# A change to a kernel

A Trainium2 kernel in raw Bass. Each change is traced through the code before it is run; then its result is given, and at the end why.

## The inputs

From the reference program:

~~~python
D_MODEL = 1024
BATCH = 1
SEQ = 2048
DEPTH = 1
DEC_BATCH = 8
DEC_SEQ = 16
PAST_LEN = 128
CHUNK = 64
D_CONV = 512
CONV_WIDTH = 31
D_SG = 512
SG_HEADS = 4
SG_HEAD_DIM = D_SG // SG_HEADS
SG_CHUNK = 128
D_MIX = D_CONV + D_SG
N_MEM = 256
X_HEADS = 4
X_HEAD_DIM = D_MODEL // X_HEADS
N_GROUPS = 4
EXPERTS_PER_GROUP = 8
N_EXPERTS = N_GROUPS * EXPERTS_PER_GROUP
TOP_K = 2
D_EXPERT = 512
MOE_BLOCK = 128
EPS = 1e-6
kernel_name = "hybrid_conv_sgmlp_memxattn_hmoe_stream_step"
~~~

The reference program's inputs, by name, type and shape:

~~~text
x_prompt: float32 [1, 2048, 1024]
x_sample: float32 [8, 16, 1024]
mem_prompt: float32 [1, 256, 1024]
state_conv: float32 [1, 8, 30, 512]
cache_mem_k: float32 [1, 8, 256, 4, 256]
cache_mem_v: float32 [1, 8, 256, 4, 256]
g_mix: float32 [1, 1024]
w_in: float32 [1, 1024, 2048]
conv_w: float32 [1, 31, 512]
conv_b: float32 [1, 512]
ln_conv_g: float32 [1, 512]
ln_conv_b: float32 [1, 512]
ln_v_g: float32 [1, 512]
ln_v_b: float32 [1, 512]
w_sg: float32 [1, 4, 128, 128]
b_sg: float32 [1, 4, 128]
w_out: float32 [1, 1024, 1024]
g_mem: float32 [1, 1024]
w_mk: float32 [1, 1024, 1024]
w_mv: float32 [1, 1024, 1024]
g_xattn: float32 [1, 1024]
w_xq: float32 [1, 1024, 1024]
w_xo: float32 [1, 1024, 1024]
g_ffn: float32 [1, 1024]
w_router_group: float32 [1, 1024, 4]
b_router_group: float32 [1, 4]
w_router_expert: float32 [1, 4, 1024, 8]
b_router_expert: float32 [1, 4, 8]
w_expert_gate: float32 [1, 32, 1024, 512]
w_expert_up: float32 [1, 32, 1024, 512]
w_expert_down: float32 [1, 32, 512, 1024]
g_final: float32 [1024]
~~~

## The kernel

This version passes the check below. Parts that the changes do not touch are left out, as marked.

~~~python
from contextlib import ExitStack, contextmanager
import numpy as np
import concourse.bass as bass
from concourse import mybir
F32 = mybir.dt.float32
I32 = mybir.dt.int32
U32 = mybir.dt.uint32
ALU = mybir.AluOpType
ACT = mybir.ActivationFunctionType
X = mybir.AxisListType.X
P = 128
D = 1024
KD = D // P
NT = 17
PT = 16
SEQS, SLEN = 8, 16
DC = 512
CG = DC // P
TAPS = 31
# ... lines 20 to 23 left out
NG, EPG, NE = 4, 8, 32
DE = 512
KE = DE // P
TOK = NT * P
# ... lines 28 to 30 left out
HALF = P // LANES
EPL = NE // LANES
REG = CAP + P
EARLY = 11
STEPS_MIN = PAIRS // P
LAST = 4
QUAD = 32
QUADS = P // QUAD
# ... lines 39 to 41 left out
EXPERT_COLS = 3 * 4096
# ... lines 43 to 48 left out
        self.v, self.half, self.par = v, half, par
    def at(self, k):
        par = (self.par + k) % 2
        return Tile(self.v + k, self.half + (self.par + k - par) // 2, par)
    def exists(self, n=NT):
        return not isinstance(self.v, int) or 0 <= self.v < n
def fixed(v):
    return Tile(v, v // 2, v % 2)
def need(eng, sem, value):
    if isinstance(value, int) and value <= 0:
        return
    eng.wait_ge(sem, value)
# ... lines 61 to 69 left out
def build(nc, I, O):
# ... lines 71 to 86 left out
    with top:
        def alloc(stack):
            def sb(name, shape, dt=F32):
                return stack.enter_context(nc.sbuf_tensor(name, shape, dt))
# ... lines 91 to 98 left out
        sb, _, sem = alloc(top)
# ... lines 100 to 102 left out
        h3_d = nc.dram_tensor("h3_scratch", [TOK + P, D], F32, kind="Internal").ap()
# ... lines 104 to 107 left out
        ident = sb("ident", [P, P])
# ... lines 109 to 129 left out
        def settle(eng):
            eng.sem_inc(settled[eng], 1)
# ... lines 132 to 160 left out
        def load_split(sp, dst, src, signal, width=D):
# ... lines 162 to 166 left out
        def turn_split(dve, dst, src):
            return dve.transpose(dst.rearrange("p k (b r) -> p b k r", r=QUAD), src.rearrange("p (b a k) -> p b k a", b=QUADS, a=QUAD))
        def row(dram, t):
            return dram[bass.ds(t.v, 1), :, :].rearrange("a p d -> (a p) d")
        with one_stage() as st:
# ... lines 172 to 177 left out
            hT = [spare[1 + i].rearrange("p (k n) -> p k n", k=KD) for i in range(2)]
# ... lines 179 to 217 left out
            pst = pb("a_pst", [P, 4, P])
            psx = pb("a_psx", [P, CG, P])
# ... lines 220 to 235 left out
            with nc.Block() as block:
# ... lines 237 to 551 left out
                def _(dve):
                    def conv(pair_half, first, taps):
                        base = pair_half * (4 * TAPS) + first * TAPS
# ... lines 555 to 571 left out
                    def conv_sample(taps):
                        base = (PT // 2) * 4 * TAPS
# ... lines 574 to 713 left out
                def _(pe):
                    def turn_first():
                        pe.wait_ge(S["normed"], 1)
                        for k in range(KD):
                            last = pe.transpose((pst if k < 4 else psy)[:, k % 4, :], xn[:].rearrange("p (j k) -> p k j", k=KD)[:, k, :], ident[:])
                            if k % 4 == 3:
                                last.then_inc(S["turned"], 1)
                    def turn_x(t, half):
                        pe.wait_ge(S["normed"], t.v + 1)
                        if t.v == 1 and half == 0:
                            pe.wait_ge(S["first_half"], 1)
                        need(pe, S["hT_done"], 2 * t.v + half)
                        for j in range(4):
                            k = 4 * half + j
                            last = pe.transpose(pst[:, j, :], xn[:].rearrange("p (j k) -> p k j", k=KD)[:, k, :], ident[:])
                        last.then_inc(S["turned"], 1)
# ... lines 730 to 898 left out
        with one_stage() as st:
# ... lines 900 to 906 left out
            pst = [pb(f"q_pst{i}", [P, 8, P]) for i in range(2)]
# ... lines 908 to 910 left out
            with nc.Block() as block:
# ... lines 912 to 954 left out
                def _(dve):
# ... lines 956 to 967 left out
                    dve.tensor_copy(qT[:], pst[1][:]).then_inc(S["t_done"], 1)
# ... lines 969 to 1041 left out
        with one_stage() as st:
# ... lines 1043 to 1058 left out
            S = {n: sem("s_" + n) for n in ("zeroed q_only ka_psum kb_psum ka_done kb_done s_psum o_psum o_done oT_psum max_done nb_done "
                                            "exp_done rc_done prob_done pT_psum pT_done oT_done h2T_done").split()}
            x1n_here = [sem(f"s_x1n_here{i}") for i in range(2)]
            with nc.Block() as block:
                @block.sync
                def _(sp):
# ... lines 1065 to 1072 left out
                    sp.wait_ge(S["s_psum"], 2)
                    for i in range(4, SEQS):
                        load_cache(sp, "cache_mem_v", i, late[i % 4], value_here[i])
                    sp.wait_ge(x1n_here[0], 16 * QUADS)
# ... lines 1077 to 1086 left out
                def _(act):
# ... lines 1088 to 1091 left out
                    for i in range(SEQS):
                        act.wait_ge(S["ka_psum"], i + 1)
                        if i >= 4:
                            act.wait_ge(S["s_psum"], 1)
                        act.activation(KTs[i % 4][:, :, 0:P], psa[:], ACT.Copy).then_inc(S["ka_done"], 1)
# ... lines 1097 to 1104 left out
                    act.activation(o_tok[:, 0:512], pso[:, 0:512], ACT.Copy).then_inc(S["o_done"], 1)
                    act.wait_ge(S["oT_psum"], 1)
                    act.activation(qT[:], psa[:], ACT.Copy).then_inc(S["oT_done"], 1)
                @block.vector
                def _(dve):
                    dve.wait_ge(S["zeroed"], 1)
                    spread(dve.tensor_copy, qT[:], 1, "q_only")
                    for i in range(SEQS):
                        if i == 1:
                            dve.wait_ge(x1n_here[1], 16 * QUADS)
                            turn_split(dve, h2T[1][:], x1n[1][:]).then_inc(S["h2T_done"], 1)
                        dve.wait_ge(S["kb_psum"], i + 1)
                        if i >= 4:
                            dve.wait_ge(S["s_psum"], 1)
                        dve.tensor_copy(KTs[i % 4][:, :, P:2 * P], psb[:]).then_inc(S["kb_done"], 1)
                    dve.wait_ge(S["s_psum"], 2)
                    dve.tensor_reduce(mx[:], pss[:], X, ALU.max).then_inc(S["max_done"], 1)
                    dve.wait_ge(S["max_done"], 1)
                    dve.tensor_scalar(nb[:], mx[:], -SCALE, None, ALU.mult).then_inc(S["nb_done"], 1)
# ... lines 1124 to 1126 left out
                    dve.tensor_tensor(prob[:], prob[:], rc[:].unsqueeze(2).to_broadcast([P, HEADS, NMEM]), ALU.mult).then_inc(S["prob_done"], 1)
# ... lines 1128 to 1132 left out
                def _(pe):
# ... lines 1134 to 1143 left out
                    def scores(u):
# ... lines 1145 to 1152 left out
                        last.then_inc(S["s_psum"], 1)
# ... lines 1154 to 1191 left out
                    for c in range(8):
                        last = pe.transpose(psa[:, c, :], o_tok[:, P * c:P * c + P], ident[:])
                    last.then_inc(S["oT_psum"], 1)
                    next_scores(12, 4)
        def load_part(eng, e, base, n, r):
            name, k, here = (("w_expert_gate", KD, gate_here), ("w_expert_up", KD, up_here), ("w_expert_down", KE, down_here))[n]
            need(eng, here, 16 * r)
            if not isinstance(r, int):
# ... lines 1200 to 1206 stand in the diff
            x2 = [sb(f"r_x2{i}", [P, D]) for i in range(2)]
            h3 = [sb(f"r_h3{i}", [P, D]) for i in range(2)]
            h3T = sb("r_h3T", [P, KD, P])
            h3s = sb("r_h3s", [P, D])
            gf = sb("r_gffn", [P, D])
# ... lines 1212 to 1254 left out
            pst = pb("r_pst", [P, KD, P])
            pss = pss_r
            psx = pb("r_psx", [P, D])
# ... lines 1258 to 1277 left out
            steps_row = sb("p_steps_row", [1, 4, NS], I32)
            loads_row = sb("p_loads_row", [1, 3, NE], I32)
            count = sb("p_count", [1, 1], I32)
            most = sb("p_most", [1, 1])
# ... lines 1282 to 1288 stand in the diff
            sg = x1r[1][:, 0:DE]
            hb = x1r[1][:, DE:2 * DE]
            hT = x1r[0][:, 0:KE * P].rearrange("p (k n) -> p k n", k=KE)
# ... lines 1292 to 1299 left out
            oidx = [sb(f"f_oidx{i}", [P, 1], I32) for i in range(2)]
            sidx = sb("f_sidx", [P, 1], I32)
# ... lines 1302 to 1306 left out
            psh = psr[:].rearrange("p (j n) -> p j n", j=4)
            psh_hi = psu[:, 256:512].rearrange("p (j n) -> p j n", j=2)
            ups = [psu[:, 0:256], psk[:, 0:256]]
            names = ("consts iotas squares1 eps1 rstd1 h2T_done s_psum max_done nb_done exp_done rc_done prob_done "
# ... lines 1311 to 1316 left out
            x2_out = [sem(f"r_x2_out{i}") for i in range(2)]
            h3_out = [sem(f"r_h3_out{i}") for i in range(2)]
            probs_here = sem("r_probs_here")
# ... lines 1320 to 1326 stand in the diff
            xr_here = [sem(f"f_xr_here{i}") for i in range(2)]
            out_out = [sem(f"f_out_out{i}") for i in range(2)]
            pair_here = [sem(f"e_pair_here{i}") for i in range(2)]
            spair_here = [sem(f"e_spair_here{i}") for i in range(2)]
            x_here = [sem(f"e_x_here{i}") for i in range(2)]
            y_out = [sem(f"e_y_out{i}") for i in range(2)]
            def count_pairs(eng):
                eng.wait_ge(T["count_known"], 1)
                return eng.value_load(count[0:1, 0:1], min_val=(STEPS_MIN + 1 - LAST) // 2, max_val=(STEPS_MAX + 1 - LAST) // 2)
            def expert_steps(eng, pairs, work):
                for t in range(1, 4):
                    work(fixed(t))
# ... lines 1339 to 1349 left out
            with nc.Block() as block:
                @block.sync
                def _(sp):
# ... lines 1353 to 1361 left out
                    def store_h3(i):
                        sp.wait_ge(S["h3_done"], i + 1)
                        sp.dma_start(h3_d[P * i + P:P * i + 2 * P, :], h3[i % 2][:]).then_inc(h3_out[i % 2], 16)
# ... lines 1365 to 1378 left out
                    for s in range(NT + 1):
# ... lines 1380 to 1392 left out
                        if s == NT - 1:
                            sp.wait_ge(S["s_psum"], NT - 1)
# ... lines 1395 to 1399 left out
                    sp.wait_ge(S["p_turned"], 1)
                    sp.wait_ge(S["prob_out"], 16 * (NT - 2))
                    for n in range(2):
                        load_part(sp, 1, 2 * EXPERT_COLS, n, 2)
                    sp.wait_ge(S["h3_done"], NT)
                    sp.dma_start(gl[:], I["g_final"].rearrange("(a d) -> a d", a=1).partition_broadcast(P).rearrange("p a d -> p (a d)")).then_inc(F["gl_here"], 16)
                    sp.wait_ge(x_here[1], 16)
                    for n in (2,):
                        load_part(sp, 1, 2 * EXPERT_COLS, n, 2)
                    sp.wait_ge(T["loads_known"], 1)
                    with sp.Fori(0, NE - 3) as g:
                        r = g + 3
                        free = sp.value_load(loads_row[0:1, 0, bass.ds(r, 1)], min_val=1, max_val=STEPS_MAX + 1)
                        e = sp.value_load(loads_row[0:1, 1, bass.ds(r, 1)], min_val=0, max_val=NE - 1)
                        base = sp.value_load(loads_row[0:1, 2, bass.ds(r, 1)], min_val=0, max_val=2 * EXPERT_COLS)
                        sp.wait_ge(T["gate_done"], free)
                        settle(sp)
                        load_part(sp, e, base, 0, r)
                        sp.wait_ge(T["up_done"], free)
                        settle(sp)
                        load_part(sp, e, base, 1, r)
                        sp.wait_ge(T["down_done"], free)
                        settle(sp)
                        load_part(sp, e, base, 2, r)
                    pairs = count_pairs(sp)
                    for i in range(2):
                        sp.wait_ge(y_out[i], 16 * (pairs + 2 - i))
# ... lines 1427 to 1432 left out
                    for here in (gate_here, up_here, down_here):
                        sp.wait_ge(here, 16 * NE)
                @block.gpsimd
                def _(pool):
                    pool.iota(iota4[:], [[1, NG]], base=0, channel_multiplier=0, allow_small_or_imprecise_dtypes=True).then_inc(S["iotas"], 1)
                    pool.iota(iota32[:], [[1, NE]], base=0, channel_multiplier=0, allow_small_or_imprecise_dtypes=True).then_inc(S["iotas"], 1)
                    pool.affine_select(out=lower[:], in_=ones[:], compare_op=ALU.is_gt, fill=0.0, base=0,
                                       pattern=[[1, P]], channel_multiplier=-1).then_inc(S["iotas"], 1)
                    pool.iota(tokens_f[:], [[P, NT], [0, 2]], base=P, channel_multiplier=1, allow_small_or_imprecise_dtypes=True).then_inc(S["iotas"], 1)
                    pool.iota(bidx[:], [[0, 1]], base=0, channel_multiplier=1, allow_small_or_imprecise_dtypes=True).then_inc(S["lists"], 1)
                    for lane in range(LANES):
                        pool.iota(first_row[:, lane:lane + 1], [[0, 1]], base=EPL * REG * lane, channel_multiplier=HALF, allow_small_or_imprecise_dtypes=True).then_inc(S["lists"], 1)
                        pool.memset(last_row[:, lane:lane + 1], float(EPL * REG * (lane + 1) - HALF)).then_inc(S["lists"], 1)
                    pool.memset(zero[:], 0.0).then_inc(S["lists"], 1)
                    pool.iota(prio[:, 0:2], [[HALF + 1, 2]], base=HALF - P, channel_multiplier=0, allow_small_or_imprecise_dtypes=True).then_inc(S["lists"], 1)
                    pool.iota(prio[:, 2:EPL], [[1, EPL - 2]], base=4 * HALF - P + 2, channel_multiplier=0, allow_small_or_imprecise_dtypes=True).then_inc(S["lists"], 1)
                    pool.memset(prio[:, EPL:EPL + 1], float(EPL - P)).then_inc(S["lists"], 1)
                    pool.iota(prio[:, EPL + 1:NE], [[1, EPL - 1]], base=3 * HALF - P + EPL + 1, channel_multiplier=0, allow_small_or_imprecise_dtypes=True).then_inc(S["lists"], 1)
                    pool.memset(load[:, 1, 0:1], 1.0).then_inc(S["lists"], 1)
                    pool.iota(load[:, 2, :], [[1, NE]], base=0, channel_multiplier=0, allow_small_or_imprecise_dtypes=True).then_inc(S["lists"], 1)
                    pool.iota(load[:, 3, 0:EPL], [[0, EPL // 2], [EXPERT_COLS, 2]], base=EXPERT_COLS, channel_multiplier=0, allow_small_or_imprecise_dtypes=True).then_inc(S["lists"], 1)
                    pool.memset(load[:, 3, EPL:NE], 0.0).then_inc(S["lists"], 1)
                    pool.iota(slot_base[:], [[0, EPL // 2], [EXPERT_COLS, 2]], base=EXPERT_COLS, channel_multiplier=0).then_inc(S["lists"], 1)
                    pool.iota(place_f[:, 0, :], [[0, 2]], base=PT * P, channel_multiplier=1, allow_small_or_imprecise_dtypes=True).then_inc(S["iotas"], 1)
                    pool.iota(place_f[:, 1:NT, :], [[P, PT], [0, 2]], base=0, channel_multiplier=1, allow_small_or_imprecise_dtypes=True).then_inc(S["iotas"], 1)
                    def rms1(i):
                        pool.wait_ge(S["squares1"], i)
                        need(pool, S["exp_done"], i - 1)
                        settle(pool)
                        pool.tensor_scalar(rs1[:, 0:1], ss1[:], EPS, SCALE ** -2, ALU.add, ALU.mult).then_inc(S["eps1"], 1)
# ... lines 1463 to 1471 left out
                    def scatter_slots(i):
                        pool.wait_ge(S["slot"], i + 1)
                        for k in range(2):
                            settle(pool)
                            pool.indirect_dma_start(out=table_d, out_offset=bass.IndirectOffsetOnAxis(ap=slot_i[i % 2][:, k:k + 1], axis=0),
                                                    in_=val[i % 2][:, k, :], in_offset=None).then_inc(scattered[i % 2], 16)
                    def fetch_pairs(t, dst, here):
                        for lane in range(LANES):
                            base = pool.value_load(steps_row[0:1, lane, bass.ds(t.v, 1)], min_val=0, max_val=NE * REG - HALF)
                            pool.dma_start(dst[HALF * lane:HALF * lane + HALF, :], table_d[bass.ds(base, HALF), :]).then_inc(here, 16)
                    def fetch(t):
                        need(pool, T["token_done"], t.v - 1)
                        settle(pool)
                        fetch_pairs(t, pair[t.par], pair_here[t.par])
                    def fetch_again(t):
                        need(pool, F["added"], 2 * t.v - 2)
                        settle(pool)
# ... lines 1489 to 1499 stand in the diff
                        settle(pool)
                        pool.indirect_dma_start(out=yb[t.par][:], out_offset=None, in_=x2_d.rearrange("t p d -> (t p) d"),
                                                in_offset=bass.IndirectOffsetOnAxis(ap=stoken[t.par][:], axis=0)).then_inc(xr_here[t.par], 16)
                    def scatter_x(t):
                        pool.wait_ge(F["added"], 2 * t.v + 2)
                        settle(pool)
                        pool.indirect_dma_start(out=x2_d.rearrange("t p d -> (t p) d"),
                                                out_offset=bass.IndirectOffsetOnAxis(ap=stoken[t.par][:], axis=0),
                                                in_=yb[t.par][:], in_offset=None).then_inc(y_out[t.par], 16)
# ... lines 1509 to 1512 left out
                    def scatter_out(t):
# ... lines 1514 to 1516 left out
                        pool.indirect_dma_start(out=O["y_p"].rearrange("b t d -> (b t) d"),
                                                out_offset=bass.IndirectOffsetOnAxis(ap=oidx[t.par][:], axis=0),
                                                in_=zb[t.par][:], in_offset=None, bounds_check=PT * P - 1, oob_is_err=False).then_inc(out_out[t.par], 16)
                    def early():
                        for i in range(2):
                            pool.wait_ge(scattered[i], 32 * ((EARLY + 2 - i) // 2))
                            pool.wait_ge(h3_out[i], 16 * ((EARLY + 2 - i) // 2))
                        for dst, here in ((pair[0], pair_here[0]), (spair[0], spair_here[0])):
                            for lane in range(LANES):
                                pool.dma_start(dst[HALF * lane:HALF * lane + HALF, :],
                                               table_d[EPL * REG * lane:EPL * REG * lane + HALF, :]).then_inc(here, 16)
# ... lines 1528 to 1555 left out
                    rstd(fixed(0))
                    scatter_out(fixed(0))
                    pairs = count_pairs(pool)
                    def work(t, j=-LAST):
                        gather_x(t)
                        if j < LAST - 2:
                            gather(t.at(2))
                        if j < LAST - 3:
                            fetch(t.at(3))
                        if j < LAST - 1:
                            fetch_again(t.at(1))
                            if j == 1:
                                pool.drain()
                            scatter_x(t)
                        else:
# ... lines 1571 to 1577 stand in the diff
                                pool.wait_ge(out_out[i], 16 * (pairs + LAST // 2 - i))
                                settle(pool)
                            pool.wait_ge(F["oidx"], 2 * (pairs + LAST // 2))
                            settle(pool)
# ... lines 1582 to 1584 left out
                        if j < LAST - 1:
                            scatter_out(t)
                    expert_steps(pool, pairs, work)
                    pool.wait_ge(F["ending_scaled"], 1)
                    pool.indirect_dma_start(out=O["y_s"].rearrange("b t d -> (b t) d"),
                                            out_offset=bass.IndirectOffsetOnAxis(ap=sidx[:], axis=0),
                                            in_=zb[1][:], in_offset=None, bounds_check=P - 1, oob_is_err=False).then_inc(F["ending_rows"], 16)
                    pool.indirect_dma_start(out=O["y_p"].rearrange("b t d -> (b t) d"),
                                            out_offset=bass.IndirectOffsetOnAxis(ap=oidx[1][:], axis=0),
                                            in_=zb[1][:], in_offset=None, bounds_check=PT * P - 1, oob_is_err=False).then_inc(F["ending_rows"], 16)
                    pool.wait_ge(F["ending_rows"], 32)
                @block.scalar
                def _(act):
                    act.dma_start(gf[:], I["g_ffn"].partition_broadcast(P).rearrange("p a d -> p (a d)")).then_inc(S["consts"], 16)
                    def square1(i):
# ... lines 1600 to 1602 left out
                        act.activation(pst[:].rearrange("p k n -> p (k n)"), x1r[i % 2][:], ACT.Square, scale=1 / 32, accum_out=ss1[:]).then_inc(S["squares1"], 1)
                    def pT_out(i):
                        act.wait_ge(S["p_turned"], 1)
                        need(act, S["o_psum"], i)
                        act.activation(pT, pst[:], ACT.Copy).then_inc(S["pT_last"], 1)
                    def h3T_out(i):
                        act.wait_ge(S["turned"], i - (NT - 3))
                        need(act, S["r_psum"], i)
                        act.activation(h3T[:], pst[:], ACT.Copy).then_inc(S["h3T_last"], 1)
# ... lines 1612 to 1644 left out
                    def silu(t):
                        act.wait_ge(T["gate_done"], t.v + 2)
                        need(act, T["h_done"], 2 * t.v)
                        act.activation(sg[:], psg[:], ACT.Silu).then_inc(T["silu_done"], 1)
# ... lines 1649 to 1668 stand in the diff
                            need(act, F["squares"], 2 * t.v + m)
                            if m == 0:
                                need(act, F["summed"], t.v)
                            if not isinstance(t.v, int):
                                settle(act)
                            act.activation(junk_f, yb[t.par][:, 512 * m:512 * m + 512], ACT.Square, scale=1 / 32,
                                           accum_out=fss[:, t.par, m:m + 1]).then_inc(F["squares"], 1)
                    act.wait_ge(S["r_psum"], NT)
                    squares(fixed(0))
                    pairs = count_pairs(act)
# ... lines 1679 to 1689 stand in the diff
                        squares(t)
                    expert_steps(act, pairs, work)
                @block.vector
                def _(dve):
# ... lines 1694 to 1699 left out
                    def h2T_out(i):
                        need(dve, x1n_here[i % 2], 16 * QUADS * ((i - 1) // 2))
                        need(dve, S["s_psum"], i - 2)
                        turn_split(dve, h2T[i % 2][:], x1n[i % 2][:]).then_inc(S["h2T_done"], 1)
                    def pT_out(i):
                        dve.wait_ge(probs_here, 16 * QUADS * i)
                        need(dve, S["o_psum"], i)
                        turn_split(dve, pT, probs).then_inc(S["pT_done"], 1)
                    def h3T_out(i):
                        dve.wait_ge(h3s_here, 16 * QUADS * (i + 1))
                        need(dve, S["r_psum"], i)
                        turn_split(dve, h3T[:], h3s[:]).then_inc(S["h3T_done"], 1)
                    def softmax(i):
                        dve.wait_ge(S["s_psum"], i)
# ... lines 1714 to 1718 left out
                        dve.tensor_scalar(nb[:], mx[:], rs1[:, 1:2], -1.0, ALU.mult, ALU.mult).then_inc(S["nb_done"], 1)
# ... lines 1720 to 1723 left out
                        dve.tensor_tensor(prob[:], prob[:], rc[:].unsqueeze(2).to_broadcast([P, HEADS, NMEM]), ALU.mult).then_inc(S["prob_done"], 1)
                    def add_x2(i):
# ... lines 1726 to 1728 left out
                        dve.tensor_tensor(x2[i % 2][:], psx[:], x1r[i % 2][:], ALU.add).then_inc(S["x2_done"], 1)
                    def make_h3(i):
                        dve.wait_ge(S["rstd"], i + 1)
                        need(dve, h3_out[i % 2], 16 * (i // 2))
                        dve.scalar_tensor_tensor(out=h3[i % 2][:], in0=x2[i % 2][:], scalar=rs[:, 1:2], in1=gf[:],
                                                 op0=ALU.mult, op1=ALU.mult).then_inc(S["h3_done"], 1)
# ... lines 1735 to 1781 left out
                    def place(i):
# ... lines 1783 to 1798 left out
                        put(dve.scalar_tensor_tensor(out=val[par][:, :, 2], in0=sooner_f[par][:], scalar=NOWHERE, in1=place_f[:, i, :], op0=ALU.mult, op1=ALU.add), "rank2")
# ... lines 1800 to 1805 left out
                        ins.then_inc(T["link"], 1)
                        dve.wait_ge(T["link"], n[0])
                    def lanes(ap):
# ... lines 1809 to 1820 stand in the diff
                        for m in range(2):
                            if m == 0 and not (isinstance(t.v, int) and t.v == 0):
                                dve.wait_ge(T["up_half"], t.v)
                            else:
                                dve.wait_ge(T["up_done"], t.v + 2)
                            c = slice(256 * m, 256 * m + 256)
                            up = psu[:, c] if isinstance(t.v, int) and t.v == 0 else ups[m]
                            dve.tensor_tensor(hb[:, c], up, sg[:, c], ALU.mult).then_inc(T["h_done"], 1)
                    def hT_out(t):
                        dve.wait_ge(T["h_turned"], 2 * t.v + 2)
                        dve.wait_ge(T["down_done"], t.v + 1)
                        dve.tensor_copy(hT[:, 2:4, :], psh_hi).then_inc(T["hT_hi"], 1)
                    def rows(t):
# ... lines 1834 to 1836 left out
                        dve.tensor_copy(stoken[t.par][:], spair[t.par][:, 0:1]).then_inc(T["stoken_done"], 1)
                        dve.tensor_copy(oidx[t.par][:], spair[t.par][:, 2:3]).then_inc(F["oidx"], 1)
                    def add_x(t):
                        dve.wait_ge(xr_here[t.par], 16 * (t.half + 1))
                        for m in range(2):
                            dve.wait_ge(T["down_done"] if m else T["y_half"], t.v + 1 + m)
                            c = slice(512 * m, 512 * m + 512)
                            dve.scalar_tensor_tensor(out=yb[t.par][:, c], in0=psx[:, c], scalar=spair[t.par][:, 1:2], in1=yb[t.par][:, c],
                                                     op0=ALU.mult, op1=ALU.add).then_inc(F["added"], 1)
                    def scale(t, done="scaled"):
# ... lines 1847 to 1850 left out
                        dve.scalar_tensor_tensor(out=zb[t.par][:], in0=yb[t.par][:], scalar=frs[:, t.par:t.par + 1], in1=gl[:],
                                                 op0=ALU.mult, op1=ALU.mult).then_inc(F[done], 1)
                    def pad_early():
                        dve.wait_ge(S["pad_psum"], 1)
                        dve.tensor_scalar(pad[:], psk[0:1, 64:64 + NE].rearrange("p (l e) -> p l e", l=LANES)[:, :, 0], float(HALF), float(HALF),
                                          ALU.min, ALU.subtract).then_inc(S["pad_size"], 1)
                        dve.wait_ge(S["pad_size"], 1)
# ... lines 1858 to 1866 stand in the diff
                        if 1 <= s - 1 < NT - 1:
                            pT_out(s - 1)
                        if 0 <= s - 2 < NT - 2:
                            h3T_out(s - 2)
                        if s == EARLY + 4:
                            pad_early()
                            tokens(fixed(0))
                            rows(fixed(0))
# ... lines 1875 to 1922 left out
                    dve.tensor_scalar(tab[:, 2:3], passed[:, 0, 0:1], float(EPL - 1), None, ALU.min).then_inc(T["listed"], 1)
                    dve.tensor_scalar(tab[:, 3:4], wanted[:], 16.0, None, ALU.mult).then_inc(T["listed"], 1)
# ... lines 1925 to 1936 left out
                    dve.wait_ge(S["s_psum"], NT - 1)
# ... lines 1938 to 1943 left out
                    pairs = count_pairs(dve)
# ... lines 1945 to 1949 left out
                    def scale_sample():
# ... lines 1951 to 1953 left out
                        dve.scalar_tensor_tensor(out=sample, in0=sample, scalar=frs[:, 2:3], in1=gl[:],
                                                 op0=ALU.mult, op1=ALU.mult).then_inc(F["sample_done"], 1)
                    def work(t, j=-LAST):
# ... lines 1957 to 1959 left out
                        if j == LAST - 1:
# ... lines 1961 to 1963 left out
                        if j < LAST - 1:
                            xT_out(t.at(1))
# ... lines 1966 to 1968 left out
                        scale(t, "scaled" if j < LAST - 1 else "ending_scaled")
                    expert_steps(dve, pairs, work)
                @block.tensor
# ... lines 1972 to 1978 stand in the diff
                    def scores(i, n):
                        if n == 0:
                            need(pe, S["h2T_done"], i - 1)
# ... lines 1982 to 1985 left out
                        if n == 1:
                            last.then_inc(S["s_psum"], 1)
                    def turn_h3(i):
                        pe.wait_ge(S["h3_done"], i + 1)
                        pe.wait_ge(S["pT_last" if i == NT - 2 else "h3T_last"], 1)
                        for k in range(KD):
                            last = pe.transpose(pst[:, k, :], h3[i % 2][:].rearrange("p (j k) -> p k j", k=KD)[:, k, :], ident[:])
# ... lines 1993 to 2014 left out
                    def ranks(i):
# ... lines 2016 to 2018 left out
                        need(pe, S["total_done"], i)
                        need(pe, S["rk"], i)
                        if i > EARLY:
# ... lines 2022 to 2035 stand in the diff
                        return pe.value_load(slot_base[0:1, bass.ds(e, 1)], min_val=EXPERT_COLS, max_val=2 * EXPERT_COLS), wanted
                    def both(out, xt, base, at, start, stop, n=512):
                        pe.matmul(out[0:HALF, :], xt[:, 0:HALF], W[:, bass.ds(base + at, n)], start=start, stop=stop)
                        return pe.matmul(out[HALF:P, :], xt[:, HALF:P], W[:, at:at + n], start=start, stop=stop)
# ... lines 2040 to 2046 stand in the diff
                        last.then_inc(T["h_turned"], 1)
# ... lines 2048 to 2054 stand in the diff
                        last.then_inc(T["gate_done"], 1)
                        pe.wait_ge(up_here, wanted)
                        need(pe, T["h_done"], 2 * t.v)
                        for m in range(2):
                            if m and isinstance(t.v, int) and t.v == 1:
                                pe.wait_ge(T["loads_known"], 1)
                            for k in range(KD):
# ... lines 2062 to 2080 stand in the diff
                    def gate_early(ks):
# ... lines 2082 to 2087 stand in the diff
                            last.then_inc(T["gate_done"], 1)
                    def up_early(ks):
                        if ks[0] == 0:
                            pe.wait_ge(up_here, 32)
                        for k in ks:
                            last = product(psu, k, 4096 + 512 * k, k == KD - 1)
                        if ks[-1] == KD - 1:
                            last.then_inc(T["up_done"], 1)
                    def turn_h_early():
                        pe.wait_ge(S["lg_done"], 2 * NT)
                        for m in range(2):
                            pe.wait_ge(T["h_done"], m + 1)
                            for k in (2 * m, 2 * m + 1):
                                last = pe.transpose(psh[:, k, :], hb[:, P * k:P * k + P], ident[:])
                            last.then_inc(T["h_turned"], 1)
                    def down_early():
                        pe.wait_ge(down_here, 32)
                        pe.wait_ge(S["x2_done"], NT)
                        pe.wait_ge(T["hT_lo"], 1)
                        pe.wait_ge(T["hT_hi"], 1)
                        for n in range(2):
# ... lines 2109 to 2113 left out
                            last.then_inc(T["down_done" if n else "y_half"], 1)
                    def turn_plan(m):
                        pe.wait_ge(T["listed"], 2 * m + 1)
                        for j in range(2):
                            last = pe.transpose(psp[0:1, 2 * m + j, :], tab[:, 2 * m + j:2 * m + j + 1], ident[:])
                        last.then_inc(T["turned"], 1)
                    pe.sem_inc(S["s_psum"], 1)
                    pe.sem_inc(T["gate_done"], 1)
                    pe.sem_inc(T["up_done"], 1)
                    pe.sem_inc(T["down_done"], 1)
                    for s in range(NT):
                        if s == EARLY + 4:
                            pe.wait_ge(S["total_done"], EARLY + 1)
                            pe.wait_ge(S["rk"], EARLY + 1)
# ... lines 2128 to 2137 stand in the diff
                        if 0 <= s - 1 < NT:
                            residual(s - 1, 0)
                            residual(s - 1, 1)
# ... lines 2141 to 2166 left out
                    for j in range(3):
                        last = pe.matmul(psk[0:1, NE * j:NE * j + NE], cols[:, j + 1:j + 2], at_place[:], start=True, stop=True)
                    last.then_inc(T["sorted"], 1)
# ... lines 2170 to 2177 stand in the diff
_INS = ["x_prompt", "x_sample", "mem_prompt", "state_conv", "cache_mem_k", "cache_mem_v", "g_mix", "w_in", "conv_w", "conv_b",
        "ln_conv_g", "ln_conv_b", "ln_v_g", "ln_v_b", "w_sg", "b_sg", "w_out", "g_mem", "w_mk", "w_mv", "g_xattn", "w_xq",
        "w_xo", "g_ffn", "w_router_group", "b_router_group", "w_router_expert", "b_router_expert", "w_expert_gate",
        "w_expert_up", "w_expert_down", "g_final"]
_OUTS = {"y_p": (1, 2048, D), "y_s": (SEQS, SLEN, D), "state_p": (HIST, DC), "state_s": (SEQS, HIST, DC),
         "k": (NMEM, D), "v": (NMEM, D), "sgv": (P, DC)}
def kernel(**inputs):
# ... lines 2185 to 2187 left out
    arrays, I, O = {}, {}, {}
    for name in _INS:
        a = np.ascontiguousarray(inputs[name])
        arrays[f"in_{name}"] = a
        I[name] = nc.dram_tensor(f"in_{name}", a.shape, mybir.dt.from_np(a.dtype), kind="ExternalInput").ap()
    for name, shape in _OUTS.items():
        O[name] = nc.dram_tensor(f"out_{name}", shape, F32, kind="ExternalOutput").ap()
# ... lines 2195 to 2199 left out
~~~

## The check

Each version is built for the chip and then run in the instruction-level simulator with its race detector on. The run must end, and the outputs must be finite and agree with the reference within bounds. A version can fail by a data race, a semaphore race, a deadlock, NaN or inf, wrong values, a read of memory that it has not written, or a refusal by the build. The simulator fills memory that was never written with NaN and refuses most reads of bytes that still belong to an earlier tile. The race detector takes semaphore waits and drains, with what follows from them, as order. Queue order serves between TensorE's matmuls and transposes, except in the row-tile case below; on another engine it does not order a compute instruction's write after an earlier compute instruction's read, whatever the distance. It also counts as data races, when nothing orders them, two engines on one PSUM bank and 32-partition quadrant, reads included; two matmuls from different row tiles of one tiling mode into one bank and quadrant; and two Pool instructions in which different Q7 cores both read or both write the same 16 partitions, the cores being counted from each operand's start partition. A wait on an engine's compute instruction covers its earlier compute instructions. Most reads of SBUF or PSUM bytes last written under another tensor's name are refused, padding included.

## Change 1, to the kernel above

~~~diff
--- before.py
+++ after.py
@@ -1200,7 +1200,7 @@
                 settle(eng)
             dst = W[:, base + 4096 * n:base + 4096 * n + 4096] if isinstance(base, int) else W[:, bass.ds(base + 4096 * n, 4096)]
             eng.dma_start(dst.rearrange("p (k n) -> p k n", k=k),
-                          I[name][0][bass.ds(e, 1), :, :].rearrange("a (k p) n -> p (a k) n", p=P)).then_inc(here, 16)
+                          I[name][0][bass.ds(e, 1), :, :].rearrange("a (k p) n -> p (a k) n" if n == 2 else "a (p k) n -> p (a k) n", p=P)).then_inc(here, 16)
         with one_stage() as st:
             sb, pb, sem = alloc(st)
             x1r = [sb(f"r_x1r{i}", [P, D]) for i in range(2)]
@@ -1282,7 +1282,7 @@
             most_i = sb("p_most_i", [1, 1], I32)
             pair = [sb(f"e_pair{i}", [P, 3]) for i in range(2)]
             spair = [sb(f"e_spair{i}", [P, 3]) for i in range(2)]
-            token = [sb(f"e_token{i}", [P, 1], I32) for i in range(2)]
+            token = [sb(f"e_token{i}", [P, QUADS], I32) for i in range(2)]
             stoken = [sb(f"e_stoken{i}", [P, 1], I32) for i in range(2)]
             xg = x1n
             xT = [h2T[1], h2T[0]]
@@ -1320,7 +1320,7 @@
             h3s_here = sem("r_h3s_here")
             scattered = [sem(f"r_scattered{i}") for i in range(2)]
             e_names = ("counted listed turned placed sorted link steps_known slots_known loads_known count_known "
-                     "token_done stoken_done x_turned xT_done gate_done up_half up_done down_done y_half silu_done h_done h_turned "
+                     "token_done stoken_done xT_done gate_done up_half up_done down_done y_half silu_done h_done h_turned "
                      "hT_lo hT_hi").split()
             T = {n: sem("e_" + n) for n in e_names}
             F = {n: sem("f_" + n) for n in "gl_here squares summed rstd scaled oidx added sidx sample_here sample_square sample_sum sample_rstd sample_done sample_out ending_rows ending_scaled".split()}
@@ -1489,11 +1489,14 @@
                         fetch_pairs(t, spair[t.par], spair_here[t.par])
                     def gather(t):
                         pool.wait_ge(T["token_done"], t.v + 1)
-                        need(pool, T["x_turned"], 2 * (t.v - 1))
+                        need(pool, T["xT_done"], t.v - 1)
                         settle(pool)
-                        pool.indirect_dma_start(out=xg[t.par][:], out_offset=None,
-                                                in_=h3_d[0:P * (EARLY + 2), :] if isinstance(t.v, int) and t.v == 0 else h3_d,
-                                                in_offset=bass.IndirectOffsetOnAxis(ap=token[t.par][:], axis=0)).then_inc(x_here[t.par], 16)
+                        h3_rows = h3_d[0:P * (EARLY + 2), :] if isinstance(t.v, int) and t.v == 0 else h3_d
+                        for b in range(QUADS):
+                            c = D // QUADS
+                            pool.indirect_dma_start(out=xg[t.par][:, c * b:c * b + c], out_offset=None,
+                                                    in_=h3_rows.rearrange("t (q c) -> (t q) c", q=QUADS),
+                                                    in_offset=bass.IndirectOffsetOnAxis(ap=token[t.par][:, b:b + 1], axis=0)).then_inc(x_here[t.par], 16)
                     def gather_x(t):
                         pool.wait_ge(T["stoken_done"], t.v + 1)
                         need(pool, y_out[1 - t.par], 16 * (t.half + t.par))
@@ -1571,7 +1574,7 @@
                             pool.wait_ge(F["sample_sum"], 1)
                             pool.tensor_tensor(frs[:, 2:3], fsum[:, 2:3], mhalf[:], ALU.pow).then_inc(F["sample_rstd"], 1)
                             for i in range(2):
-                                pool.wait_ge(x_here[i], 16 * (pairs + LAST // 2))
+                                pool.wait_ge(x_here[i], 16 * QUADS * (pairs + LAST // 2))
                                 settle(pool)
                                 pool.wait_ge(pair_here[i], 32 * (pairs + LAST // 2))
                                 settle(pool)
@@ -1649,20 +1652,15 @@
                     def hT_out(t):
                         act.wait_ge(T["h_turned"], 2 * t.v + 1)
                         act.wait_ge(T["down_done"], t.v + 1)
-                        act.activation(hT[:, 0:2, :], psh[:, 0:2, :], ACT.Copy).then_inc(T["hT_lo"], 1)
-                    def xT_out(t):
-                        act.wait_ge(T["x_turned"], 2 * t.v + 1)
-                        need(act, T["up_done"], t.v)
-                        act.activation(xT[t.par][:, 0:4, :], pst[:, 0:4, :], ACT.Copy).then_inc(T["xT_done"], 1)
+                        for k in range(2):
+                            act.activation(hT[:, k, :], psh[:, k, :], ACT.Copy).then_inc(T["hT_lo"], 1)
                     gate_exps(NT - 1)
                     act.wait_ge(S["x2_done"], NT - 1)
                     silu(fixed(0))
                     act.wait_ge(S["x2_done"], NT)
                     act.wait_ge(T["h_turned"], 2)
                     for m in range(2):
-                        act.activation(hT[:, 2 * m:2 * m + 2, :], psh[:, 2 * m:2 * m + 2, :], ACT.Copy).then_inc(T["hT_hi" if m else "hT_lo"], 1)
-                    act.wait_ge(S["s_psum"], NT - 1)
-                    xT_out(fixed(1))
+                        act.activation(hT[:, 2 * m:2 * m + 2, :], psh[:, 2 * m:2 * m + 2, :], ACT.Copy).then_inc(T["hT_hi" if m else "hT_lo"], 1 if m else 2)
                     def squares(t):
                         for m in range(2):
                             act.wait_ge(F["added"], 2 * t.v + m + 1)
@@ -1679,11 +1677,7 @@
                     def work(t, j=-LAST):
                         silu(t)
                         hT_out(t)
-                        if j < LAST - 1:
-                            xT_out(t.at(1))
-                        else:
-                            act.wait_ge(T["xT_done"], 4 * (pairs + 2))
-                            settle(act)
+                        if j == LAST - 1:
                             act.wait_ge(F["sample_here"], 16)
                             act.activation(pst[:].rearrange("p k n -> p (k n)"), sample, ACT.Square, scale=1 / 32,
                                            accum_out=fss[:, 2, 0:1]).then_inc(F["sample_square"], 1)
@@ -1809,12 +1803,16 @@
                         return ap.rearrange("p a (l e) -> p a l e", l=LANES)
                     def tokens(t):
                         dve.wait_ge(pair_here[t.par], 32 * (t.half + 1))
-                        need(dve, x_here[t.par], 16 * t.half)
-                        dve.tensor_copy(token[t.par][:], pair[t.par][:, 0:1]).then_inc(T["token_done"], 1)
+                        need(dve, x_here[t.par], 16 * QUADS * t.half)
+                        for b in range(QUADS):
+                            for q in range(QUADS):
+                                last = dve.tensor_scalar(token[t.par][QUAD * q:QUAD * q + QUAD, b:b + 1], pair[t.par][QUAD * b:QUAD * b + QUAD, 0:1],
+                                                         float(QUADS), float(q), ALU.mult, ALU.add)
+                        last.then_inc(T["token_done"], 1)
                     def xT_out(t):
-                        dve.wait_ge(T["x_turned"], 2 * t.v + 2)
+                        dve.wait_ge(x_here[t.par], 16 * QUADS * (t.half + 1))
                         need(dve, T["up_done"], t.v)
-                        dve.tensor_copy(xT[t.par][:, 4:8, :], pst[:, 4:8, :]).then_inc(T["xT_done"], 1)
+                        turn_split(dve, xT[t.par][:], xg[t.par][:]).then_inc(T["xT_done"], 1)
                     def hidden(t):
                         dve.wait_ge(T["silu_done"], t.v + 1)
                         need(dve, T["h_turned"], 2 * t.v)
@@ -1858,9 +1856,8 @@
                         dve.tensor_tensor(total[0:1, 0:NE:EPL], total[0:1, 0:NE:EPL], pad[:], ALU.subtract).then_inc(S["padded"], 1)
                     def xT_early():
                         dve.wait_ge(S["s_psum"], NT - 2)
-                        dve.wait_ge(T["x_turned"], 2)
-                        for m in range(2):
-                            dve.tensor_copy(xT[0][:, 4 * m:4 * m + 4, :], pst[:, 4 * m:4 * m + 4, :]).then_inc(T["xT_done"], 1)
+                        dve.wait_ge(x_here[0], 16 * QUADS)
+                        turn_split(dve, xT[0][:], xg[0][:]).then_inc(T["xT_done"], 1)
                     for s in range(NT):
                         if 1 <= s and s + 1 < NT:
                             h2T_out(s + 1)
@@ -1972,7 +1969,7 @@
                 def _(pe):
                     def turn_p(i):
                         pe.wait_ge(S["prob_done"], i)
-                        pe.wait_ge(T["xT_done"], 2)
+                        pe.wait_ge(S["squares1"], NT - 1)
                         for k in range(KD):
                             last = pe.transpose(pst[:, k, :], prob.rearrange("p h (j k) -> p k (h j)", k=KD)[:, k, :], ident[:])
                         last.then_inc(S["p_turned"], 1)
@@ -2022,14 +2019,6 @@
                             pe.wait_ge(S["padded"], 1)
                         pe.matmul(psk[:, 0:NE], lower[:], picked[i % 2][:], start=True, stop=False)
                         pe.matmul(psk[:, 0:NE], ones[:], total[:], start=False, stop=True).then_inc(S["rank_psum"], 1)
-                    def turn_x(t, ks):
-                        if ks[0] == 0:
-                            pe.wait_ge(x_here[t.par], 16 * (t.half + 1))
-                            need(pe, T["xT_done"], 2 * t.v)
-                        for k in ks:
-                            last = pe.transpose(pst[:, k, :], xg[t.par][:, P * k:P * k + P], ident[:])
-                        if ks[-1] in (3, 7):
-                            last.then_inc(T["x_turned"], 1)
                     def weights(t):
                         e = pe.value_load(steps_row[0:1, 2, bass.ds(t.v, 1)], min_val=0, max_val=EPL - 1)
                         wanted = pe.value_load(steps_row[0:1, 3, bass.ds(t.v, 1)], min_val=16, max_val=16 * NE)
@@ -2040,7 +2029,7 @@
                     def turn_h(t, m):
                         pe.wait_ge(T["h_done"], 2 * t.v + m + 1)
                         if m == 0:
-                            need(pe, T["hT_lo"], t.v)
+                            need(pe, T["hT_lo"], 2 * t.v)
                             need(pe, T["hT_hi"], t.v)
                         for k in (2 * m, 2 * m + 1):
                             last = pe.transpose(psh_hi[:, k - 2, :] if m else psh[:, k, :], hb[:, P * k:P * k + P], ident[:])
@@ -2048,7 +2037,7 @@
                     def work(t, j=-LAST):
                         base, wanted = second if isinstance(t.v, int) and t.v == 1 else weights(t)
                         pe.wait_ge(gate_here, wanted)
-                        pe.wait_ge(T["xT_done"], 2 * t.v + 2)
+                        pe.wait_ge(T["xT_done"], t.v + 1)
                         need(pe, T["silu_done"], t.v)
                         for k in range(KD):
                             last = both(psg, xT[t.par][:, k, :], base, 512 * k, k == 0, k == KD - 1)
@@ -2062,19 +2051,18 @@
                                 last = both(ups[m], xT[t.par][:, k, :], base, 4096 + 512 * k + 256 * m, k == 0, k == KD - 1, 256)
                             last.then_inc(T["up_done" if m else "up_half"], 1)
                         turn_h(t, 0)
-                        if j < LAST - 1:
-                            turn_x(t.at(1), (0, 1, 2, 3))
-                            turn_x(t.at(1), (4, 5, 6, 7))
                         turn_h(t, 1)
                         pe.wait_ge(down_here, wanted)
                         need(pe, F["added"], 2 * t.v)
-                        for m in range(2):
-                            pe.wait_ge(T["hT_hi" if m else "hT_lo"], t.v + 1)
+                        for k in range(2):
+                            pe.wait_ge(T["hT_lo"], 2 * t.v + k + 1)
                             for n in range(2):
-                                for k in (2 * m, 2 * m + 1):
-                                    last = both(psx[:, 512 * n:512 * n + 512], hT[:, k, :], base, 8192 + 1024 * k + 512 * n, k == 0, k == KE - 1)
-                                if m:
-                                    last.then_inc(T["down_done" if n else "y_half"], 1)
+                                both(psx[:, 512 * n:512 * n + 512], hT[:, k, :], base, 8192 + 1024 * k + 512 * n, k == 0, False)
+                        pe.wait_ge(T["hT_hi"], t.v + 1)
+                        for n in range(2):
+                            for k in (2, 3):
+                                last = both(psx[:, 512 * n:512 * n + 512], hT[:, k, :], base, 8192 + 1024 * k + 512 * n, False, k == KE - 1)
+                            last.then_inc(T["down_done" if n else "y_half"], 1)
                     def product(out, k, at, stop):
                         pe.matmul(out[0:HALF, :], xT[0][:, k, 0:HALF], W[:, EXPERT_COLS + at:EXPERT_COLS + at + 512], start=(k == 0), stop=stop)
                         return pe.matmul(out[HALF:P, :], xT[0][:, k, HALF:P], W[:, at:at + 512], start=(k == 0), stop=stop)
@@ -2082,6 +2070,7 @@
                         if ks[0] == 0:
                             pe.wait_ge(gate_here, 32)
                             pe.wait_ge(S["exp_done"], NT - 1)
+                            pe.wait_ge(T["xT_done"], 1)
                         for k in ks:
                             last = product(psg, k, 512 * k, k == KD - 1)
                         if ks[-1] == KD - 1:
@@ -2128,10 +2117,6 @@
                             pe.matmul(psk[:, 64:64 + NE], ones[:], total[:], start=True, stop=True).then_inc(S["pad_psum"], 1)
                         if 2 <= s < NT:
                             scores(s, 0)
-                            if s + 1 == NT:
-                                pe.wait_ge(S["squares1"], NT - 1)
-                                turn_x(fixed(0), (0, 1, 2, 3))
-                                turn_x(fixed(0), (4, 5, 6, 7))
                             scores(s, 1)
                         if 0 <= s - 3 < NT:
                             ranks(s - 3)
@@ -2170,8 +2155,6 @@
                     pe.wait_ge(T["steps_known"], 1)
                     pairs = count_pairs(pe)
                     second = weights(fixed(1))
-                    turn_x(fixed(1), (0, 1, 2, 3))
-                    turn_x(fixed(1), (4, 5, 6, 7))
                     expert_steps(pe, pairs, work)
         r_stack.close()
         e_stack.close()
~~~

### Trace

1. The diff, in order.
- `load_part`: the gate and up loads (n = 0, 1) use `"a (p k) n"`; down (n = 2) keeps `"(k p)"`. DRAM source only; W columns unchanged.
- `token[i]` grows from [P, 1] to [P, 4] I32, 12 bytes per partition each.
- Semaphore `x_turned` is removed.
- `gather`: four indirect DMAs per step into xg[par][:, 256b:256b+256], each adding 16 to x_here[par]; its reuse wait becomes `xT_done` t-1.
- Pool tail: x_here wait multiplied by QUADS.
- ACT: `xT_out` is gone; hT_out makes two one-chunk copies, each adding 1 to hT_lo; the early copy adds 2 to hT_lo.
- ACT `work`: the final xT_done wait is gone.
- DVE: `tokens` writes 16 blocks; `xT_out` and `xT_early` use turn_split.
- PE: turn_p waits on squares1; all turn_x calls go; hT_lo and xT_done waits are rescaled; the down loop is reordered on psx; gate_early waits on xT_done 1.

2. Does the new layout compute the same product? turn_split views src as [p, b=4, k=8, a=32] and dst as [p, b, k, r=32]. In quadrant Q this gives xT[32Q+a, k, 32b+r] = xg[32Q+r, 256b+8a+k]. tokens writes token[32q+r, b] = 4·pair[32b+r, 0] + q, and the gather indexes `"t (q c) -> (t q) c"`, so xg[32q+r, 256b+c] = h3[token(32b+r), 256q+c]. Then xT[p, k, n] = h3[token n, 8p+k]. Weights loaded as `(p k)` put row 8p+k at partition p, chunk k. The contraction matches for gate and up. Down contracts over hT, built from hb in 128-wide slices, and keeps `(k p)`. Values closed.

3. Are the sixteen token writes legal? Each has one SBUF input and immediate scalars, 32 partitions starting at a quadrant. Where b and q differ, input and output start in different quadrants, but the two-input hang of the Trainium skill's VectorE page needs two SBUF tensor inputs. Largest index is about 4·2303+3, exact in fp32. `last.then_inc(T["token_done"], 1)` covers the fifteen earlier writes.

4. Token and xg reuse. tokens(2) needs x_here[0] ≥ 64, all four gathers of t=0. tokens(3) needs x_here[1] ≥ 64. gather(2) needs xT_done ≥ 1, the turn that read xg[0]; a middle gather(10) needs 9, and the ninth increment is xT_out(8), the last reader of xg[0]. Each DVE xT_out waits for 64·(half+1). The Pool tail waits for 64·(pairs+2). Closed.

5. xT reuse. xT[0] is h2T[1]; scores(15) leaves s_psum at 15 = NT-2, the wait in xT_early. For xT_out(2), up_done ≥ 2: the initial increment plus up of step 0. PE waits xT_done t+1, and gate_early waits 1. Closed. xT[1] is h2T[0]; DVE has `dve.wait_ge(S["s_psum"], NT - 1)` before the work, while the line calling xT_out(fixed(1)) is left out.

6. pst without turn_x. square1 writes pst as scratch on ACT. turn_p formerly followed xT_done 2, itself after squares1 NT-1; it now waits squares1 NT-1 directly. The sample square writes pst on ACT after `act.wait_ge(S["r_psum"], NT)`. The router products need h3T, copied from pst by h3T_out, so that read is ordered. No PE write to pst remains in the expert steps.

7. hT counts. The early copy gives hT_lo 2; down_early waits 1, met by the one increment of 2. At t=1, turn_h needs 2 and the down products wait 3 then 4; at t=2, needs 4, waits 5 and 6. ACT makes exactly two increments per step, in queue order. Is a chunk overwritten while PE reads it? hT_out waits `down_done` t+1, which covers step t-1. Closed.

8. Down accumulation. Each psx bank n gets start at k=0 in each HALF group of partitions, then k=1 with start False, then k=2, 3. Bank 0 and bank 1 interleave, but the zero region is one bank, so neither clears the other. y_half and down_done follow k=3 of n=0 and n=1. Closed.

9. Is there a cycle? Pool work(t) issues gather(t+2), needing xT_done t+1, given by DVE xT_out(t+1) in work(t). That waits x_here from gather(t+1), issued in the preceding Pool step. add_x(t) waits on gather_x(t), which Pool issues before gather(t+2). No cycle appears in the printed lines.

10. Every reader of x_here must be rescaled, since a gather now adds 64. DVE and Pool readers are. The sync block keeps `sp.wait_ge(x_here[1], 16)`, between the `gl` load and the part-2 load of expert 1. Before the change one gather, t=1, supplied exactly 16. Now gather(1) issues four DMAs with no completion wait between them, each with `.then_inc(x_here[t.par], 16)`. Which increment meets 16?

11. Is something ordering those four? The loop over b has no wait inside; settle(pool) stands before it. Queue order is not completion order: the Trainium skill's DMA page says DMAs in flight sharing a semaphore can fill one another's count, so 16 may be made of the first DMA's increment, another's, or a mixture. Other visible multi-DMA groups are waited for whole: 32 for pairs, `16 * QUADS` for x1n_here. load_part waits for 16·r on its own semaphore before adding the next increment. The wait at 16 is the only printed one inside a group of unordered increments.

12. Could it be harmless? The load after it writes W, not xg, so early release need not corrupt data, and values may well be right. That does not make the wait determinate: different increments can meet it, which is the semaphore race the check names. Gather(1) always runs and the sync engine always executes this wait. If sync arrives only after 64 has landed the value is still reachable by any of the four, since nothing orders sync after them.

13. Weighing. Layout, counts, PSUM and reuse close from the printed lines. The one fault is the unscaled `sp.wait_ge(x_here[1], 16)` against four unordered increments of 16. It does not depend on data and should be reported as a semaphore race before outputs are compared. Remaining doubt lies in whether the detector treats the four same-queue DMA increments as ordered.

Verdict before the run: it fails with a semaphore race (chance of passing: 23 in 100).

### Result

The version failed with a semaphore race.

~~~text
SemaphoreRace: SP (I-7943) waits for semaphore $230 e_x_here1 >= 16, which can be met by Pool (I-8508) (incremented it to 16) and also by Pool (I-8517) (incremented it to 64): on hardware the wait may pass after either.
~~~

## Trying a fix

Steps 10 to 12 found it: `sp.wait_ge(x_here[1], 16)` was left unscaled while gather(1) adds four unordered increments of 16. The message names that SP wait on `e_x_here1`, met by Pool I-8508 at 16 or I-8517 at 64. The wait has to count all four.

~~~diff
--- before.py
+++ after.py
@@ -1404,5 +1404,5 @@
                     sp.wait_ge(S["h3_done"], NT)
                     sp.dma_start(gl[:], I["g_final"].rearrange("(a d) -> a d", a=1).partition_broadcast(P).rearrange("p a d -> p (a d)")).then_inc(F["gl_here"], 16)
-                    sp.wait_ge(x_here[1], 16)
+                    sp.wait_ge(x_here[1], 16 * QUADS)
                     for n in (2,):
                         load_part(sp, 1, 2 * EXPERT_COLS, n, 2)
~~~

At 64 the SP wait counts every increment of gather(1). The next increments on `x_here[1]` come from gather(3), which follows `token_done` of tokens(3), and that follows DVE's own wait for 64, so they are ordered after the counted ones. The wait adds no cycle, because gather(1) does not need the part-2 load of expert 1. The other printed readers of `x_here` are already scaled. What remains is a second fault behind the first, in left-out lines or values. Chance of passing: 85 in 100.

The patched version passed the check.

The run confirms that the wait at 64 removes the reported race and that nothing else in the patched version fails the check; it was not run on a chip. The patch cures the fault and keeps the whole change. The part-2 load of expert 1 waits for all of gather(1), as it did before the change. A wait for `T["xT_done"]` at 2 could likely pace that load as well, untested; it rests on the left-out call of xT_out(fixed(1)).

## Why change 1 failed

A wait for at least a count races when an increment that it did not count can meet it in place of one that it counted, and is ordered neither after the wait nor after the increments that it counted. Here nothing orders the four increments of gather(1) against each other or after sync's wait at 16. The message shows that such a wait is refused; the Trainium skill's DMA page agrees that DMAs in flight which share a semaphore can fill each other's count. Before the change, `gather` of t=1 was a single DMA, so just one increment could meet the wait.

On a chip the harm is likely nil (not run). All four DMAs are issued after `pool.wait_ge(T["token_done"], t.v + 1)`, and sync's next load goes to W, not `xg`. An early pass would only start that load sooner. The readers of `xg` wait for the full 64. The indeterminate wait itself is real on hardware.

The trace in hindsight. Steps 10 and 11 decided it. Step 9 is false where it says `xT_done` t+1 is "given by DVE xT_out(t+1) in work(t)". With one increment per step from t=0, the count t+1 is reached by xT_out(t), which runs one step earlier; step 4's own figures, 9 from xT_out(8), say so. The absence of a cycle there still stands, and the patched version ran to the end. The result settles the doubt in step 13: the detector does not take the same-queue DMA increments as ordered. Step 5 rests on a left-out line for the call of xT_out(fixed(1)), and step 12's "Gather(1) always runs" on a left-out call.

To carry over. When one DMA is split into several that add to the same semaphore, find every wait on it in every engine's block, including waits that only pace an unrelated load, and check that every increment which the wait does not count is ordered after the wait or after the increments that it counts. A wait for the whole group meets this when the next group is ordered after it, as gather(3) is here.
